# A change to a kernel

A Trainium2 kernel in raw Bass. Each change is traced through the code before it is run; then its result is given, and at the end why.

## The inputs

From the reference program:

~~~python
D_MODEL = 1024
BATCH = 1
SEQ = 512
DEPTH = 1
DEC_BATCH = 1
DEC_SEQ = 1024
PAST_LEN = 128
D_MIX = D_MODEL
A_WIDTH = D_MIX // 2
B_WIDTH = D_MIX - A_WIDTH
CHUNK = 128
A_HEADS = 4
A_HEAD_DIM = A_WIDTH // A_HEADS
POOL_WINDOWS = (2, 4, 8, 16)
B_GROUPS = len(POOL_WINDOWS)
B_GROUP_DIM = B_WIDTH // B_GROUPS
N_GROUPS = 4
EXPERTS_PER_GROUP = 8
N_EXPERTS = N_GROUPS * EXPERTS_PER_GROUP
TOP_K = 2
D_EXPERT = D_MODEL // 2
ROW_BLOCK = 128
N_MOD = 6
LN_EPS = 1e-5
ALPHA = (2.0 * DEPTH) ** 0.25
BETA = (8.0 * DEPTH) ** -0.25
kernel_name = "hybrid_sgu_pool_hmoe_encoder"
_drawn_inputs = setup_inputs
def setup_inputs(seed: int = 0) -> dict:
    key = jax.random.key(seed)
    ks = jax.random.split(key, 26)
    L = DEPTH
    def nrm(k, shape, s):
        return jax.random.normal(k, shape, jnp.float32) * s
    return {
        "x_prompt": nrm(ks[0], (BATCH, SEQ, D_MODEL), 1.0),
        "x_sample": nrm(ks[1], (DEC_BATCH, DEC_SEQ, D_MODEL), 1.0),
        "c_prompt": nrm(ks[2], (BATCH, D_MODEL), 1.0),
        "c_sample": nrm(ks[3], (DEC_BATCH, D_MODEL), 1.0),
        "w_ada": nrm(ks[4], (L, D_MODEL, N_MOD * D_MODEL), D_MODEL ** -0.5),
        "b_ada": nrm(ks[5], (L, N_MOD * D_MODEL), 0.02),
        "w_in": nrm(ks[6], (L, D_MODEL, 2 * A_WIDTH + B_WIDTH), D_MODEL ** -0.5),
        "v_norm_g": 1.0 + nrm(ks[7], (L, A_WIDTH), 0.02),
        "v_norm_b": nrm(ks[8], (L, A_WIDTH), 0.02),
        "w_spatial": nrm(ks[9], (L, A_HEADS, CHUNK, CHUNK), CHUNK ** -0.5),
        "b_spatial": 1.0 + nrm(ks[10], (L, A_HEADS, CHUNK), 0.1),
        "w_pool": nrm(ks[11], (L, B_GROUPS, B_GROUP_DIM, B_GROUP_DIM), B_GROUP_DIM ** -0.5),
        "pool_scale": 1.0 + nrm(ks[12], (L, B_WIDTH), 0.1),
        "w_out": nrm(ks[13], (L, D_MIX, D_MODEL), BETA * D_MIX ** -0.5),
        "ln1_g": 1.0 + nrm(ks[14], (L, D_MODEL), 0.02),
        "ln1_b": nrm(ks[15], (L, D_MODEL), 0.02),
        "w_route_group": nrm(ks[16], (L, D_MODEL, N_GROUPS), D_MODEL ** -0.5),
        "b_route_group": nrm(ks[17], (L, N_GROUPS), 0.01),
        "w_route_expert": nrm(ks[18], (L, D_MODEL, N_EXPERTS), D_MODEL ** -0.5),
        "b_route_expert": nrm(ks[19], (L, N_GROUPS, EXPERTS_PER_GROUP), 0.01),
        "w_gate_up": nrm(ks[20], (L, N_EXPERTS, D_MODEL, 2 * D_EXPERT), D_MODEL ** -0.5),
        "w_down": nrm(ks[21], (L, N_EXPERTS, D_EXPERT, D_MODEL), BETA * D_EXPERT ** -0.5),
        "ln2_g": 1.0 + nrm(ks[22], (L, D_MODEL), 0.02),
        "ln2_b": nrm(ks[23], (L, D_MODEL), 0.02),
    }
def setup_inputs(seed=0):
    import zlib
    import numpy as np
    out = dict(_drawn_inputs(seed))
    spreads = {}
    factors = {'v_norm_g': 5.944,
     'v_norm_b': 8.0,
     'b_route_group': 20.694,
     'b_route_expert': 13.566,
     'ln2_g': 7.961,
     'ln2_b': 8.214,
     'b_spatial': 3.036,
     'pool_scale': 2.76}
    for name, (base, spread) in spreads.items():
        noise = np.random.default_rng([zlib.crc32(name.encode()), seed]).standard_normal(out[name].shape)
        drawn = base * np.exp(spread * noise) if base else spread * noise
        out[name] = __import__('jax').numpy.asarray(drawn.astype(out[name].dtype))
    for name, factor in factors.items():
        out[name] = (out[name] * factor).astype(out[name].dtype)
    return out
~~~

## The kernel

This version passes the check below. Parts that the changes do not touch are left out, as marked.

~~~python
from contextlib import ExitStack
import concourse.bass as bass
from concourse import mybir
F32 = mybir.dt.float32
F32R = mybir.dt.float32r
I32 = mybir.dt.int32
ACT = mybir.ActivationFunctionType
ALU = mybir.AluOpType
AX = mybir.AxisListType
P = 128
D = 1024
KD = D // P
SEQS = (512, 1024)
T = sum(SEQS)
NT = T // P
SEQ_TILES = ((0, SEQS[0] // P), (SEQS[0] // P, NT))
AW = D // 2
HEADS = 4
WINDOWS = (2, 4, 8, 16)
NG = 4
EPG = 8
NE = NG * EPG
DE = D // 2
KE = DE // P
NMOD = 6
EPS = 1e-5
ALPHA = 2.0 ** 0.25
PAIRS = 2 * T
# ... lines 29 to 34 stand in the diff
ROUND = float(3 * 2 ** 22 * P)
F_SLOTS = 4
F_BANKS = 4
GU_SLOTS = 7
DN_SLOTS = 4
ADA_N = 256
CB = 2 * KD
NCOL = CB + HEADS + len(WINDOWS)
PT = 2 * P
NP = T // PT
FIRST_PAIRS, LAST_PAIRS = (0, 2), (1, 5)
EDGE = 8
HALO = 16
PW = HALO + PT + EDGE
ADA0_SLOTS = 3
WIN_SLOTS = 3
N_OPEN = 2
# ... lines 52 to 80 left out
def encoder(nc, ins, outs):
    ctx = ExitStack()
    with ctx:
# ... lines 84 to 89 left out
        class Region:
            def __init__(self, start):
                self.at = start
            def take(self, name, shape, dt=F32):
                n = 4
                for s in shape[1:]:
                    n *= s
                t = nc.alloc_sbuf_tensor_at(name, list(shape), dt, offset=self.at)
                self.at += (n + 31) // 32 * 32
                assert self.at <= top, (name, self.at - top)
                return t
# ... lines 101 to 115 left out
        assert r.at <= C0
# ... lines 117 to 120 left out
        for at in (Z0, Z0 + 16 * KB, C0 + 1312 + 40 * KB):
            ada0_raw.append(Region(at).take(f"ada0_raw{len(ada0_raw)}", [P, KD, ADA_N]))
# ... lines 123 to 137 left out
        C1 = r.at
# ... lines 139 to 146 left out
        KEPT0 = r.at
# ... lines 148 to 153 left out
        for s in range(2):
            hT_h.append(r.take(f"hT_h{s}", [P, KD, PT], F32R))
            h_raw.append(Region(r.at).take(f"h_raw{s}", [P, KD, PT]))
            hT_l.append(r.take(f"hT_l{s}", [P, KD, PT], F32R))
        XS0 = r.at
        xs = r.take("xs", [P, D])
        V0 = r.at
# ... lines 161 to 163 left out
        PB0 = r.at
        pbuf = r.take("pbuf", [P, len(WINDOWS), PW])
        AB0 = r.at
        assert PB0 == C0 + 1312 + 40 * KB
        abuf = r.take("abuf", [P, len(WINDOWS), PW])
        SP0 = r.at
        w_spT = r.take("w_spT", [P, HEADS, P])
        s_off = r.take("s_off", [P, HEADS, P])
        mod_rows = [Region(r.at - 2 * KB + KB * s).take(f"mod_rows{s}", [P, ADA_N // 4]) for s in range(2)]
# ... lines 173 to 190 left out
        assert r.at <= TOP0
# ... lines 192 to 215 left out
        iota_b = r.take("iota_b", [P, COLS])
# ... lines 217 to 220 left out
        vals = r.take("vals", [P, 2, NT])
        both = r.take("both", [P, 2, NE])
        earlier = r.take("earlier", [P, 2, NE])
# ... lines 224 to 233 left out
        blk_f = r.take("blk_f", [P, 2, 2])
        in_f = r.take("in_f", [P, 2, 2])
        assert r.at <= Z0 + 16 * KB
        r = Region(Z0)
        pick_v = r.take("pick_v", [P, 2, 2, COLS], F32R)
        pick_in = r.take("pick_in", [P, 2, 2, P], F32R)
        assert r.at <= Z0 + 8 * KB
# ... lines 241 to 254 left out
        xT_h = r.take("xT_h", [P, KD, P], F32R)
        xT_l = r.take("xT_l", [P, KD, P], F32R)
        act_s = r.take("act_s", [P, DE])
        aT_h = r.take("aT_h", [P, KE, P], F32R)
        aT_l = r.take("aT_l", [P, KE, P], F32R)
        WT0 = r.at
        x0_at = C0 + 17792
        r = Region(x0_at)
        x0T_h = r.take("x0T_h", [P, KD, P], F32R)
        x0T_l = r.take("x0T_l", [P, KD, P], F32R)
        xg0 = r.take("xg0", [P, D])
        assert x0_at >= C1 + 4 * KD * P * 4 and x0_at >= C0 + DN_SLOTS // 2 * 2 * D * 4 and r.at <= C0 + DN_SLOTS * 2 * D * 4
        r = Region(WT0 + 2 * KB)
        y_sb = r.take("y_sb", [P, D])
        g_idx = r.take("g_idx", [P, 1], I32)
        s_idx = r.take("s_idx", [P, 1], I32)
        g_idx0 = r.take("g_idx0", [P, 1], I32)
# ... lines 272 to 278 stand in the diff
        gw = r.take("gw", [P, NT])
        ex = r.take("ex", [P, NT])
        den = r.take("den", [P, NT])
        tab_neg = r.take("tab_neg", [P, COLS])
        spare = r.take("spare", [1, 1])
        assert r.at <= WT0 + 2 * KB
        iota_r = Region(r.at - 32 - COLS * 4).take("iota_r", [P, P])
        r = Region(C0)
        diag = r.take("diag", [P, 2, NT, P])
        diag_r = r.take("diag_r", [P, len(PE_TILES), P])
        ones_row = r.take("ones_row", [1, P], F32R)
        assert r.at <= C0 + DN_SLOTS // 2 * 2 * D * 4
        fin = []
        for at in (W0 + 16 * KB, W0 + (8 * GU_SLOTS + 16) * KB):
            r = Region(at)
            fin += [r.take(f"fin{len(fin)}", [P, D]) for _ in range(NT // 2)]
            assert r.at == at + 24 * KB
# ... lines 296 to 312 left out
        assert r.at <= W0 + 2 * GU_SLOTS * 2 * D * 4
# ... lines 314 to 318 left out
        assert r.at <= W0 + 2 * GU_SLOTS * 2 * D * 4 + DN_SLOTS // 2 * 2 * D * 4 and 2 * (NE - 1) % DN_SLOTS == DN_SLOTS // 2
# ... lines 320 to 329 left out
        assert r.at <= C0 + 44 * KB
        ps = [ctx.enter_context(nc.psum_tensor(f"bank{b}", [P, 512], F32)) for b in range(8)]
        mod_d = nc.dram_tensor("mod_rows", (2, NMOD * D), F32).ap()
        h2_d = nc.dram_tensor("h2_rows", (1 + T, D), F32).ap()
        x1_d = nc.dram_tensor("x1_rows", (T, D), F32).ap()
# ... lines 335 to 346 left out
        S = {n: sem(n) for n in (
# ... lines 348 to 357 left out
            " logit_made logit_read lT_made lT_copied"
            " rt_consts sel_ready ranked rank_read pick_ready picked tab_ready eid_ready list_pe list_dve w_act"
# ... lines 360 to 388 left out
        def _(sp):
# ... lines 390 to 578 left out
            for t in range(NT):
# ... lines 580 to 582 left out
                for part in ((slice(0, 512), slice(512, D)) if t == 0 else (slice(0, D),)):
                    sp.dma_start(y0[s][:, part], y_d[bass.ds(t * P, P), part]).then_inc(y_loaded[s] if part.start == 0 else S["y_half"], 16)
                    sp.dma_start(y1[s][:, part], y_d[bass.ds(T + t * P, P), part]).then_inc(y_loaded[s] if part.start == 0 else S["y_half"], 16)
# ... lines 586 to 589 left out
        def _(pool):
# ... lines 591 to 614 left out
            def routing_consts():
# ... lines 616 to 622 left out
                for dst, pattern, at, step in ((iota_c[:], [[-1, P]], 0, 0), (iota_b[:], [[P, COLS]], 0, 0), (iota_p[:], [[0, 1]], 0, 1), (tiles128[:], [[P, EBLK]], 0, 0),
                                               (rev[:], [[-1, NE]], NE, 0), (first_row[:], [[T, NE]], 0, 0),
                                               (vals[:, 0, :], [[P, NT]], 1, 1), (vals[:, 1, :], [[-P, NT]], -1, -1)):
                    nc.gpsimd.iota(dst, pattern=pattern, base=at, channel_multiplier=step,
# ... lines 627 to 644 left out
            pool.wait_ge(S["tab_ready"], 1)
            pool.wait_ge(S["h2_stored"], 16 * NT)
            pool.wait_ge(S["x1_ready"], NT)
            def column(i):
                return pool.value_load(block_c[0:1, bass.ds(i, 1)], min_val=0, max_val=COLS - 1)
            def gather_first():
                nc.gpsimd.tensor_copy(g_idx0[:], table_g[:, 0:1]).then_inc(S["idx_ready"], 1)
                pool.wait_ge(S["idx_ready"], 1)
                nc.gpsimd.indirect_dma_start(out=xg0[:], out_offset=None, in_=h2_d,
                                             in_offset=bass.IndirectOffsetOnAxis(ap=g_idx0[:, 0:1], axis=0)).then_inc(S["gathered0"], 16)
            def gather(i):
                if not (isinstance(i, int) and i == 1):
                    pool.wait_ge(S["gathered"], 16 * (i - 1))
                    pool.wait_ge(S["xgT_made"], i)
                nc.gpsimd.tensor_copy(g_idx[:], table_g[:, bass.ds(column(i), 1)]).then_inc(S["idx_ready"], 1)
                pool.wait_ge(S["idx_ready"], i + 1)
                pool.sem_inc(S["pool_carrier"], 1)
# ... lines 662 to 668 stand in the diff
                                             in_=y_sb[:], in_offset=None, bounds_check=PAIRS - 1,
                                             oob_is_err=False).then_inc(S["y_scattered"], 16)
                nc.gpsimd.iota(iota_r[:], pattern=[[1, P]], base=0, channel_multiplier=0,
                               allow_small_or_imprecise_dtypes=True).then_inc(S["rt_consts"], 1)
            def scatter(i):
                pool.wait_ge(S["y_scattered"], 16 * i + 16)
                nc.gpsimd.tensor_copy(s_idx[:], table_s[:, bass.ds(column(i), 1)]).then_inc(S["y_idx"], 1)
                pool.wait_ge(S["y_idx"], i + 1)
                pool.wait_ge(S["y_ready"], i + 2)
                pool.sem_inc(S["pool_carrier"], 1)
                nc.gpsimd.indirect_dma_start(out=y_d, out_offset=bass.IndirectOffsetOnAxis(ap=s_idx[:, 0:1], axis=0),
                                             in_=y_sb[:], in_offset=None, bounds_check=PAIRS - 1,
                                             oob_is_err=False).then_inc(S["y_scattered"], 16)
            gather_first()
            pool.wait_ge(S["eid_ready"], 1)
            gather(1)
            n_blocks = pool.value_load(block_n[0:1, 0:1], min_val=NE, max_val=MAXBLK)
            last_block = pool.value_load(block_n[0:1, 1:2], min_val=NE - 1, max_val=MAXBLK - 1)
# ... lines 687 to 692 stand in the diff
            scatter(0)
            with pool.Fori(2, last_block) as i:
                gather(i + 2)
                scatter(i - 1)
            scatter(last_block - 1)
            pool.wait_ge(S["gathered"], 16 * n_blocks)
            pool.sem_inc(S["pool_carrier"], 1)
            for t in range(NT):
                if t < NT - 1:
                    pool.wait_ge(S["f_stats"], 2 * t + 2)
                    st.done(nc.gpsimd.tensor_scalar(f_varr[:, t:t + 1], f_sqsum[:, t:t + 1], 1.0 / D, EPS, ALU.mult, ALU.add))
                    st.sync()
                else:
                    pool.wait_ge(S["f_stats"], 2 * NT + 1)
                nc.gpsimd.tensor_tensor(f_rstd[:, t:t + 1], f_varr[:, t:t + 1], half_neg[:], ALU.pow).then_inc(S["f_rstd_made"], 1)
        @block.scalar
        def _(act):
# ... lines 710 to 718 left out
            def high_h(t):
                half = slice(t % 2 * P, (t % 2 + 1) * P)
# ... lines 721 to 727 left out
            def high_win(k):
                act.wait_ge(win_loaded[k % WIN_SLOTS], 16 * (k // WIN_SLOTS + 1))
                for part in ((slice(0, AW), slice(AW, 3 * AW)) if k == 0 else (slice(0, 3 * AW),)):
# ... lines 731 to 868 left out
            def high_aT(i):
                act.wait_ge(S["aT_e_made"], i + 1)
                nc.scalar.activation(aT_h[:], ps[4][:].rearrange("p (k m) -> p k m", k=KE), ACT.Copy).then_inc(S["aT_h_made"], 1)
# ... lines 872 to 928 left out
                    act.wait_ge(S["g2_added"], 16)
                silu(i)
                if not first:
                    high_xT(i + 1)
                with act.If(e < e_next):
                    high_gu(e_next, 3)
                if first:
                    for c in range(2):
                        high_dn(0, c)
                else:
                    with act.If(expert_of(i - 1) < e):
                        for c in range(2):
                            high_dn(e, c)
                    take_y(i - 1)
                high_aT(i)
            expert_block(0, first=True)
            expert_block(1)
# ... lines 946 to 952 stand in the diff
                        last = nc.scalar.activation(diag[:, c, t, :], ident[:], ACT.Copy, scale=wts[:, c, t:t + 1])
                last.then_inc(S["w_act"], 1)
            make_diag(0, N_DIAG)
            act.wait_ge(S["list_dve"], 8)
            act.wait_ge(S["dn_used"], 2 * last_block + 2)
            for b in range(2):
                nc.scalar.activation(last_h[:, 512 * b:512 * (b + 1)], ps[2 + b][:], ACT.Copy, scale=last_w[:, 0:1]).then_inc(S["w_act"], 1)
            act.wait_ge(S["last_loaded"], 64)
            nc.scalar.activation(bias_h[:], ln2_b[0:1, :], ACT.Copy).then_inc(S["w_act"], 1)
            make_diag(N_DIAG, NT)
            def f_store(t, lo=0, hi=D):
                q = 0 if t < SEQ_TILES[0][1] else 1
                nc.scalar.dma_start(y_out[q][bass.ds((t - SEQ_TILES[q][0]) * P, P), lo:hi], fin[t][:, lo:hi]).then_inc(S["f_stored"], 16)
            def f_copy(t):
                i = PE_TILES.index(t)
                for b in range(2):
                    act.wait_ge(S["f_summed"], 2 * i + b + 1)
# ... lines 970 to 991 left out
        def _(dve):
            st = Steps(dve, S["dve_steps"], S["dve_carrier"])
            nv = nc.vector
            def step(ins):
                st.done(ins)
                st.sync()
# ... lines 998 to 1012 left out
            def low_win(k):
                dve.wait_ge(S["win_h_made"], k + 2)
                part = slice(AW if k == 0 else 0, 3 * AW)
# ... lines 1016 to 1059 left out
            for part in (slice(0, HALO), slice(HALO + PT, PW)):
                st.done(nv.memset(pbuf[:, :, part], 0.0))
            st.sync()
            def modulate(t):
                q, half = 0 if t < SEQ_TILES[0][1] else 1, slice(t % 2 * P, (t % 2 + 1) * P)
# ... lines 1065 to 1069 left out
            def low_h(t):
                half = slice(t % 2 * P, (t % 2 + 1) * P)
# ... lines 1072 to 1084 left out
            def gate_u(i):
                dve.wait_ge(S["off_ready"], 1)
                dve.wait_ge(S["s_made"], i + 1)
                for h in range(HEADS):
                    c = slice(h % 2 * PT, (h % 2 + 1) * PT)
# ... lines 1090 to 1096 left out
            def pool_p(i):
# ... lines 1098 to 1107 left out
                for e, here, first in ((0, i in FIRST_PAIRS, 0), (1, i in LAST_PAIRS, PT - EDGE)):
                    if here:
                        for g, w in enumerate(WINDOWS):
                            c = slice(first + HALO - w // 2, first + HALO - w // 2 + EDGE)
                            st.done(nv.tensor_tensor(abuf[:, g, c], abuf[:, g, c], edge_w[:, e, g, :], ALU.mult))
                        st.sync()
                        for g, w in enumerate(WINDOWS):
                            c = slice(first + HALO - w // 2, first + HALO - w // 2 + EDGE)
                            st.done(nv.tensor_tensor(abuf[:, g, c], abuf[:, g, c], pbuf[:, g, first + HALO:first + HALO + EDGE], ALU.subtract))
                for g, w in enumerate(WINDOWS):
                    c = slice(lo + HALO - w // 2, hi + HALO - w // 2)
# ... lines 1119 to 1210 left out
            def logits_out(t):
                dve.wait_ge(S["logit_made"], t + 1)
                nv.tensor_tensor(logits[:, t, :], ps[5][:, 0:NG + NE] if t == NT - 1 else ps[6][:, 2 * P:2 * P + NG + NE], router_b[:], ALU.add).then_inc(S["logit_read"], 1)
            def first_max(dst, tmp, mx, src, n, how=ALU.is_equal):
# ... lines 1215 to 1217 left out
                step(nv.tensor_reduce(em[:], tmp, AX.X, ALU.max))
                step(nv.tensor_tensor(dst, tmp, em[:, :, None].to_broadcast([P, 2, n]), how))
            def select(j):
                a, b = 2 * j, 2 * j + 2
                G, E = logits[:, a:b, 0:NG], logits[:, a:b, NG:NG + NE]
                dve.wait_ge(S["logit_read"], b)
# ... lines 1224 to 1226 left out
                step(nv.tensor_reduce(gm[:], G, AX.X, ALU.max))
                first_max(g_b[:], g_b[:], gm, G, NG, ALU.not_equal)
                step(nv.scalar_tensor_tensor(e2[:].rearrange("p t (g e) -> p t g e", g=NG), g_b[:, :, :, None].to_broadcast([P, 2, NG, EPG]), -FAR,
                                             E.rearrange("p t (g e) -> p t g e", g=NG), ALU.mult, ALU.add))
                step(nv.tensor_reduce(v12[:, 0, a:b], e2[:], AX.X, ALU.max))
                first_max(oh[:, 0], e_t[:], v12[:, 0, a:b], e2[:], NE)
                step(nv.scalar_tensor_tensor(e2[:], oh[:, 0], -2 * FAR, e2[:], ALU.mult, ALU.add))
                step(nv.tensor_reduce(v12[:, 1, a:b], e2[:], AX.X, ALU.max))
                first_max(oh[:, 1], e_t[:], v12[:, 1, a:b], e2[:], NE)
                nv.tensor_tensor(both[:], oh[:, 0], oh[:, 1], ALU.add).then_inc(S["sel_ready"], 1)
                dve.wait_ge(S["sel_ready"], 2 * j + 1)
                nv.tensor_tensor(earlier[:, 1, :], earlier[:, 0, :], both[:, 0, :], ALU.add).then_inc(S["sel_ready"], 1)
                dve.wait_ge(S["sel_ready"], 2 * j + 2)
            def places(j):
                dve.wait_ge(S["ranked"], j + 1)
                nv.tensor_tensor(pos[:], ps[4][:, 0:2 * NE].rearrange("p (t e) -> p t e", t=2),
                                 first_row[:, None, :].to_broadcast([P, 2, NE]), ALU.add).then_inc(S["rank_read"], 1)
                dve.wait_ge(S["rank_read"], j + 1)
                step(nv.tensor_tensor(prod[:], oh[:], pos[:, None, :, :].to_broadcast([P, 2, 2, NE]), ALU.mult))
                step(nv.tensor_reduce(slot_f[:], prod[:], AX.X, ALU.add))
                step(nv.tensor_scalar(slot_r[:], slot_f[:], 0.5 - P // 2, ROUND, ALU.add, ALU.add))
                st.done(nv.tensor_scalar(blk_f[:], slot_r[:], ROUND, None, ALU.subtract))
                step(nv.scalar_tensor_tensor(in_f[:], slot_r[:], ROUND, slot_f[:], ALU.subtract, ALU.subtract))
            def picks(j):
                if j >= 1:
# ... lines 1252 to 1260 stand in the diff
                q = 0 if t < SEQ_TILES[0][1] else 1
                second(t, q)
                if t == 2:
                    logits_out(0)
                if t < NT - 2:
                    low_z(t + 2, t % 2, t // 2 + 1)
                else:
                    if t == NT - 1:
                        places(4)
                if t == 0:
                    edge_out(NP - 1, 6, 2)
                    dve.wait_ge(S["rt_consts"], 11)
                h2_out(t, q)
                if t == NT - 1:
                    picks(4)
                    logits_out(t - 1)
                x1_out(t)
                if t == 1:
                    gain_first(1)
                    gain_last(1)
                if 2 <= t < NT - 1:
                    logits_out(t - 1)
                    if t % 2 == 0:
                        select(t // 2 - 1)
                    else:
                        places((t - 3) // 2)
                        picks((t - 3) // 2)
            logits_out(NT - 1)
            select(5)
            nv.tensor_tensor(total[:], earlier[:, 1, :], both[:, 1, :], ALU.add).then_inc(S["list_dve"], 1)
            places(5)
            picks(5)
            dve.wait_ge(S["list_pe"], 1)
# ... lines 1294 to 1302 stand in the diff
            st.done(nv.tensor_reduce(le_n[:], ended[:], AX.X, ALU.add))
            step(nv.tensor_tensor(ended_at[:], ended[:], end, ALU.mult))
            st.done(nv.tensor_reduce(le_at[:], ended_at[:], AX.X, ALU.max))
            st.done(nv.tensor_copy(block_n[:, 0:1], ps[5][0:1, NE:NE + 1]))
            st.done(nv.tensor_copy(block_n[:, 2:3], ps[5][0:1, NE - 1:NE]))
            st.done(nv.tensor_scalar(block_n[:, 1:2], ps[5][0:1, NE:NE + 1], -1.0, None, ALU.add))
            step(nv.tensor_scalar(e_col[:, 0:1], le_n[:], float(NE - 1), None, ALU.min))
            step(nv.tensor_tensor(since[:], iota_p[0:TAB, :], le_at[:], ALU.subtract))
            step(nv.scalar_tensor_tensor(e_col[:, 1:2], e_col[:, 0:1], float(EBLK), since[:], ALU.mult, ALU.add))
            nv.tensor_scalar(e_col[:, 1:2], e_col[:, 1:2], float(COLS - 1), None, ALU.min).then_inc(S["list_dve"], 1)
            step(nv.tensor_reduce(gmax[:], logits[:, :, 0:NG], AX.X, ALU.max))
            st.done(nv.tensor_tensor(g_a[:], logits[:, :, 0:NG], gmax[:, :, None].to_broadcast([P, NT, NG]), ALU.subtract))
            st.sync()
            nv.tensor_tensor(ex[:], v12[:, 1, :], v12[:, 0, :], ALU.subtract).then_inc(S["list_dve"], 1)
            dve.wait_ge(S["list_pe"], 3)
            st.done(nv.tensor_copy(block_e[:], ps[5][0:1, 0:TAB]))
            nv.tensor_copy(block_c[:], ps[5][0:1, TAB:2 * TAB]).then_inc(S["eid_ready"], 1)
            st.sync()
            def low_gu(e, c):
                dve.wait_ge(S["gu_split_h"], 4 * e + c + 1)
                nv.tensor_tensor(gu_slot(gu_l, e, c), gu_slot(gu_raw, e, c), gu_slot(gu_h, e, c).bitcast(F32), ALU.subtract).then_inc(S["gu_split_l"], 1)
# ... lines 1324 to 1330 left out
                nv.tensor_tensor(act_s[:], ps[6 if isinstance(i, int) and i == 0 else 1][:], act_s[:], ALU.mult).then_inc(S["act_ready"], 1)
            def low_aT(i):
                dve.wait_ge(S["aT_h_made"], i + 1)
                nv.tensor_tensor(aT_l[:], ps[4][:].rearrange("p (k m) -> p k m", k=KE), aT_h[:].bitcast(F32), ALU.subtract).then_inc(S["aT_l_made"], 1)
            def low_x0T():
                dve.wait_ge(S["x1_ready"], NT)
                for b in range(2):
                    dve.wait_ge(S["xT_h_made"], b + 1)
                    nv.tensor_tensor(x0T_l[:, 4 * b:4 * b + 4, :], ps[2 + b][:].rearrange("p (k m) -> p k m", k=4),
                                     x0T_h[:, 4 * b:4 * b + 4, :].bitcast(F32), ALU.subtract).then_inc(S["xT_l_made"], 1)
            def low_xT(i):
                dve.wait_ge(S["xT_h_made"], i + 2)
                bank = 0 if isinstance(i, int) and i == 1 else 2
                for b in range(2):
                    last = nv.tensor_tensor(xT_l[:, 4 * b:4 * b + 4, :], ps[bank + b][:].rearrange("p (k m) -> p k m", k=4),
                                            xT_h[:, 4 * b:4 * b + 4, :].bitcast(F32), ALU.subtract)
                last.then_inc(S["xT_l_made"], 1)
# ... lines 1348 to 1360 stand in the diff
                step(nv.tensor_scalar(tab_u[:], v, 0.0, NO_ROW, ALU.is_equal, ALU.mult))
                nv.scalar_tensor_tensor(table_s[:], tab_neg[:], -1.0, tab_u[:], ALU.add, ALU.add).then_inc(S["tab_ready"], 1)
            def weights():
                dve.wait_ge(S["w_act"], 1)
                st.done(nv.tensor_reduce(gw[:], g_a[:], AX.X, ALU.add))
                step(nv.tensor_scalar(den[:], ex[:], 1.0, None, ALU.add))
                step(nv.tensor_tensor(den[:], den[:], gw[:], ALU.mult))
                step(nv.reciprocal(wts[:, 0, :], den[:]))
                nv.tensor_tensor(wts[:, 1, :], wts[:, 0, :], ex[:], ALU.mult).then_inc(S["tab_ready"], 1)
            def expert_block(i, first=False, second=False):
                e, e_next = expert_of(i), expert_of(i + 1)
                with dve.If(e < e_next):
                    for c in range(1 if first else 2 if second else 3):
                        low_gu(e_next, c)
                if first:
                    low_xT(1)
                    with dve.If(e < e_next):
                        for c in (1, 2):
                            low_gu(e_next, c)
                gate(i)
                if first:
                    scatter_table()
                else:
                    low_xT(i + 1)
                if second:
                    with dve.If(e < e_next):
                        low_gu(e_next, 2)
                with dve.If(e < e_next):
                    low_gu(e_next, 3)
# ... lines 1390 to 1410 left out
            last_col = dve.value_load(block_c[0:1, bass.ds(last_block, 1)], min_val=0, max_val=COLS - 1)
# ... lines 1412 to 1414 left out
            step(nv.tensor_scalar(last_i[:, 1:2], last_s, 7, None, ALU.logical_shift_right))
            step(nv.tensor_copy(last_f[:], last_i[:]))
            dve.wait_ge(S["rt_consts"], 12)
            nv.tensor_scalar(row_sel[:], iota_r[:], last_f[:, 0:1], None, ALU.is_equal).then_inc(S["list_dve"], 1)
            step(nv.tensor_scalar(col_sel[:], iota_r[:, 0:2 * NT], last_f[:, 1:2], None, ALU.is_equal))
            step(nv.tensor_tensor(tile_sel[:], col_sel[:, 0:NT], col_sel[:, NT:2 * NT], ALU.add))
# ... lines 1421 to 1432 left out
            for b in range(2):
                c = slice(512 * b, 512 * (b + 1))
# ... lines 1435 to 1439 left out
            def f_residual(t):
# ... lines 1441 to 1443 left out
                for b in range(2):
                    dve.wait_ge(S["y_summed"], 2 * t + b + 1)
                    c = slice(512 * b, 512 * (b + 1))
# ... lines 1447 to 1470 left out
        def _(pe):
            mm = nc.tensor.matmul
            def warm(bank, n):
                for _ in range(n):
                    mm(ps[bank][:, 0:P], ident[:], ident[:], start=True, stop=True)
            def three(out, lh, ll, rh, rl, start, stop):
                mm(out, lh, rh, start=start, stop=False)
                mm(out, lh, rl, start=False, stop=False)
                return mm(out, ll, rh, start=False, stop=stop)
# ... lines 1480 to 1483 left out
            def chunk(bank, j, part, k, s, start, stop):
                out, c = ps[bank + j // 2][:, j % 2 * PT:(j % 2 + 1) * PT], slice(part * AW + j * P, part * AW + (j + 1) * P)
                mm(out, win_h[:, k, c], hT_h[s][:, k, :], start=start, stop=False)
                mm(out, win_h[:, k, c], hT_l[s][:, k, :], start=False, stop=False)
                return mm(out, win_l[:, k, c], hT_h[s][:, k, :], start=False, stop=stop)
            def v_part(half, k, s, start, stop):
                c, m = slice(AW, 2 * AW), slice(half * P, (half + 1) * P)
                return three(ps[4 + half][:], hT_h[s][:, k, m], hT_l[s][:, k, m], win_h[:, k, c], win_l[:, k, c], start, stop)
            def ada0_mm(k):
# ... lines 1493 to 1502 left out
                for kk in range(KD):
                    for j in range(4):
                        last = mm(ps[6 + k % 2][32 * j:32 * j + 2, 0:w], c_cols[:, kk, :], ada0_raw[slot][:, kk, j * w:(j + 1) * w],
                                  start=kk == 0, stop=kk == KD - 1)
                last.then_inc(S["ada_made"], 1)
            def mod_columns(k):
                pe.wait_ge(S["mod_row"], k + 1)
                for a in range(2):
                    pick_rows = ident[0:98, :].rearrange("p (c a m) -> p a c m", c=2, a=2)[:, a, :, 0:2]
                    last = mm(ps[6 + k % 2][64 * a:64 * (a + 1), 0:4], mod_rows[k % 2][0:98, :], pick_rows, start=True, stop=True)
# ... lines 1513 to 1520 left out
            def late_mm(i, where):
                if (i, where) in POINTS:
# ... lines 1523 to 1525 left out
                    for kk in range(KD):
                        for j in range(4):
                            last = mm(ps[POINT_BANK[where]][32 * j:32 * j + 2, 0:w], c_cols[:, kk, :], ada_raw[slot][:, kk, j * w:(j + 1) * w],
                                      start=kk == 0, stop=kk == KD - 1)
                    last.then_inc(S["late_made"], 1)
            def spatial(i):
                pe.wait_ge(S["v_normed"], 2 * i + 2)
                for h in range(HEADS):
                    for a in range(2):
                        c = h % 2 * PT + a * P
                        last = mm(ps[4 + h // 2][:, c:c + P], v_sb[:, a, h * P:(h + 1) * P], w_spT[:, h, :], start=True, stop=True)
                last.then_inc(S["s_made"], 1)
            def spatial_weights(j):
# ... lines 1539 to 1544 left out
                elif j == 1:
                    pe.wait_ge(S["wspT_ready"], 1)
                    mm(ps[5][0:1, :], half_neg[:], w_spT[:].rearrange("p h q -> p (h q)"), start=True, stop=True).then_inc(S["rowsum_made"], 1)
                elif j == 2:
                    pe.wait_ge(S["rowsum_ready"], 1)
                    pe.wait_ge(S["sp_rows_loaded"], 32)
                    for h in range(HEADS):
                        last = mm(ps[4][:, h * P:(h + 1) * P], sp_l[:, h * P:(h + 1) * P], sp_r[:, h * P:(h + 1) * P], start=True, stop=True)
# ... lines 1553 to 1555 left out
            def w_pool_mm(i):
                pe.wait_ge(S["pooled"], i + 1)
                lo = pooled_from(i)
                for g, w in enumerate(WINDOWS):
                    c = g % 2 * PT + EDGE
                    last = mm(ps[6 + g // 2][:, c + lo:c + PT - EDGE], w_pool[:, g, :], abuf[:, g, lo + HALO - w // 2:PT - EDGE + HALO - w // 2], start=True, stop=True)
                last.then_inc(S["b_made"], 1)
            def edge_mm(bank):
                for g, w in enumerate(WINDOWS):
                    last = mm(ps[bank][:, g * EDGE:(g + 1) * EDGE], w_pool[:, g, :], abuf[:, g, PT - EDGE + HALO - w // 2:PT + HALO - w // 2], start=True, stop=True)
# ... lines 1566 to 1569 left out
            warm(6, 8)
            warm(7, 8)
# ... lines 1572 to 1579 left out
            warm(5, 9)
# ... lines 1581 to 1682 left out
            def route(t):
                pe.wait_ge(S["h2T_copied"], t + 1)
                if 1 <= t < NT - 1:
                    pe.wait_ge(S["logit_read"], t)
                for k in range(KD):
                    last = mm(ps[5][:, 0:NG + NE] if t == NT - 1 else ps[6][:, 2 * P:2 * P + NG + NE], h2T[:, k, :], router_w[:, k, :], start=k == 0, stop=k == KD - 1)
                last.then_inc(S["logit_made"], 1)
            def route_parts(t):
                pe.wait_ge(S["h2T_copied"], t + 1)
                pe.wait_ge(S["logit_read"], t)
                for k in range(KD):
                    g = k % 2 * P // 2
                    last = mm(ps[6][g:g + NG + NE, 0:P], router_w[:, k, :], h2T[:, k, :], start=k < 2, stop=k >= KD - 2)
                last.then_inc(S["lT_made"], 1)
            def route_sum(t):
                pe.wait_ge(S["lT_copied"], t - 1)
                mm(ps[6][:, 2 * P:2 * P + NG + NE], lT[0:P // 2 + NG + NE, :], fold[0:P // 2 + NG + NE, :], start=True, stop=True).then_inc(S["logit_made"], 1)
            def rank(j):
                out = ps[4][:, 0:2 * NE]
                pe.wait_ge(S["h2T_copied"], min(2 * j + 3, NT))
                pe.wait_ge(S["sel_ready"], 2 * j + 2)
                mm(out, tri[:], both[:].rearrange("p t e -> p (t e)"), start=True, stop=False)
                mm(out, ones[:], earlier[:].rearrange("p t e -> p (t e)"), start=False, stop=True).then_inc(S["ranked"], 1)
            def pick(j):
# ... lines 1707 to 1713 stand in the diff
                pe.wait_ge(S["res_ready"], NT - 1)
                for n in range(n0, n1):
                    b, k = n // KD, n % KD
                    last = mm(ps[b][0:2, :], c_cols[:, k, :], g2_raw[b][:, k, :], start=k == 0, stop=k == KD - 1)
                if n1 == 2 * KD:
                    last.then_inc(S["g2_made"], 1)
            pe.wait_ge(S["u_gelu"], 2 * NP)
            for b in range(2):
                mix_half(0, b, first=True)
            spatial(NP - 1)
            pe.wait_ge(S["b_copied"], NP - 1)
            w_pool_mm(NP - 1)
            mix_half(1, 0)
            pe.wait_ge(S["b_copied"], NP)
            edge_mm(6)
            mix_half(1, 1)
            for t in range(2, NT):
# ... lines 1731 to 1739 left out
                if t >= 5 and t % 2 == 1:
                    pick((t - 5) // 2)
                mix_half(t, 1)
                if t == 2:
                    pe.wait_ge(S["fb_copied"], 2)
                    route(0)
                h2_transposes(t - 1)
            g2_part(0, 1)
            rank(4)
            route(NT - 2)
            g2_part(1, 4)
            h2_transposes(NT - 1)
            g2_part(4, 5)
            route(NT - 1)
            pick(4)
            g2_part(5, 8)
            rank(5)
# ... lines 1757 to 1763 stand in the diff
            pe.wait_ge(S["list_dve"], 3)
# ... lines 1765 to 1770 stand in the diff
                if isinstance(i, int) and i == 0:
                    x = xg0
                    pe.wait_ge(S["gathered0"], 16)
                else:
                    pe.wait_ge(S["gathered"], 16 * i)
                if isinstance(i, int) and i == 1:
                    bank = 0
                    pe.wait_ge(S["g2_row"], 2)
                elif isinstance(i, int) and i == 2:
                    pe.wait_ge(S["xT_l_made"], 2)
                elif not (isinstance(i, int) and i == 0):
                    pe.wait_ge(S["xT_l_made"], i + 1)
                for k in range(KD):
                    last = nc.tensor.transpose(ps[bank + k // 4][:, (k % 4) * P:(k % 4 + 1) * P], x[:, k * P:(k + 1) * P], ident[:])
                last.then_inc(S["xgT_made"], 1)
            def gate_up_first():
                for c in range(4):
# ... lines 1788 to 1791 left out
                    for b in range(2):
                        n = slice(512 * b, 512 * (b + 1))
# ... lines 1794 to 1799 left out
            def gate_up(i, e, chunks=range(4)):
# ... lines 1801 to 1804 left out
                for c in chunks:
                    pe.wait_ge(S["gu_split_l"], 4 * e + c + 1)
                    w_h, w_l = gu_slot(gu_h, e, c), gu_slot(gu_l, e, c)
                    for b in range(2):
                        n = slice(512 * b, 512 * (b + 1))
# ... lines 1810 to 1813 left out
            def a_transposes_e(i):
# ... lines 1815 to 1817 left out
                for k in range(KE):
                    last = nc.tensor.transpose(ps[4][:, k * P:(k + 1) * P], act_s[:, k * P:(k + 1) * P], ident[:])
                last.then_inc(S["aT_e_made"], 1)
            def down(i, e, halves=range(2)):
                pe.wait_ge(S["aT_l_made"], i + 1)
                pe.wait_ge(S["y_ready"], i + 1)
                for c in halves:
                    pe.wait_ge(S["dn_split_l"], 2 * e + c + 1)
                    w_h, w_l = dn_slot(dn_h, e, c), dn_slot(dn_l, e, c)
                    for b in range(2):
                        n = slice(512 * b, 512 * (b + 1))
                        for k in range(2):
                            kk = 2 * c + k
                            last = three(ps[5 + b][:], aT_h[:, kk, :], aT_l[:, kk, :], w_h[:, k, n], w_l[:, k, n], kk == 0, kk == KE - 1)
                    last.then_inc(S["dn_used"], 1)
            def down_last():
                pe.wait_ge(S["aT_h_made"], last_block + 1)
                pe.wait_ge(S["dn_split_l"], 2 * NE - 1)
                w_h, w_l = dn_slot(dn_h, NE - 1, 0), dn_slot(dn_l, NE - 1, 0)
                for b in range(2):
                    n = slice(512 * b, 512 * (b + 1))
                    for k in range(2):
                        mm(ps[2 + b][:], aT_h[:, k, :], w_h[:, k, n], start=k == 0, stop=False)
                        mm(ps[2 + b][:], aT_h[:, k, :], w_l[:, k, n], start=False, stop=False)
                pe.wait_ge(S["aT_l_made"], last_block + 1)
                for b in range(2):
                    n = slice(512 * b, 512 * (b + 1))
                    for k in range(2):
                        last = mm(ps[2 + b][:], aT_l[:, k, :], w_h[:, k, n], start=False, stop=False)
                last.then_inc(S["dn_used"], 1)
            def expert_of(i):
                return pe.value_load(block_e[0:1, bass.ds(i, 1)], min_val=0, max_val=NE - 1)
            x_transposes(0)
            warm(6, 10)
            pe.wait_ge(S["eid_ready"], 1)
            n_blocks = pe.value_load(block_n[0:1, 0:1], min_val=NE, max_val=MAXBLK)
            last_block = pe.value_load(block_n[0:1, 1:2], min_val=NE - 1, max_val=MAXBLK - 1)
            gate_up_first()
            e_second = expert_of(1)
            gate_up(1, e_second, range(2))
            a_transposes_e(0)
            gate_up(1, e_second, range(2, 4))
            x_transposes(2)
            down(0, 0)
            a_transposes_e(1)
            with pe.Fori(2, last_block) as i:
                e_before, e = expert_of(i - 1), expert_of(i)
                gate_up(i, e)
                x_transposes(i + 1)
                down(i - 1, e_before)
                a_transposes_e(i)
            gate_up(last_block, NE - 1)
            e_before = expert_of(last_block - 1)
            down(last_block - 1, e_before, (0,))
# ... lines 1872 to 1877 left out
            mm(ps[7][:, 0:2 * NT], row_selT[:], wts[:].rearrange("p c t -> p (c t)"), start=True, stop=True).then_inc(S["list_pe"], 1)
            w_h, w_l = dn_slot(dn_h, NE - 1, 1), dn_slot(dn_l, NE - 1, 1)
            pe.wait_ge(S["dn_split_l"], 2 * NE)
            for b in range(2):
                n = slice(512 * b, 512 * (b + 1))
# ... lines 1883 to 1887 left out
            def ahead_high(t, b):
                mm(ps[2 * t + b][:], onehot[:, t, :], last_h[:, 512 * b:512 * (b + 1)], start=True, stop=False)
            def ahead_low(t, b):
                mm(ps[2 * t + b][:], onehot[:, t, :], last_l[:, 512 * b:512 * (b + 1)], start=False, stop=False)
# ... lines 1892 to 1902 left out
            for t in range(NT):
# ... lines 1904 to 1909 left out
                for b in range(2):
                    n = slice(512 * b, 512 * (b + 1))
                    if t + b == 1 and b == 1:
                        pe.wait_ge(S["y_half"], 32)
                    mm(ps[bank + b][:], diag[:, 0, t, :], y0[slot][:, n], start=not ahead, stop=False)
                    last = mm(ps[bank + b][:], diag[:, 1, t, :], y1[slot][:, n], start=False, stop=ahead)
                    if not ahead:
                        mm(ps[bank + b][:], onehot[:, t, :], last_h[:, n], start=False, stop=False)
                        last = mm(ps[bank + b][:], onehot[:, t, :], last_l[:, n], start=False, stop=True)
                    last.then_inc(S["y_summed"], 1)
            for i, t in enumerate(PE_TILES):
                pe.wait_ge(S["list_dve"], 11)
                pe.wait_ge(S["f_gated"], t + 1)
                for b in range(2):
                    n, out = slice(512 * b, 512 * (b + 1)), ps[2 * (t % F_BANKS) + b][:]
                    mm(out, ones_row[:], bias_h[:, n], start=True, stop=False)
                    mm(out, ones_row[:], bias_l[:, n], start=False, stop=False)
                pe.wait_ge(S["f_diag"], i + 1)
                pe.wait_ge(S["f_gained"], t + 1)
                for b in range(2):
                    n, out = slice(512 * b, 512 * (b + 1)), ps[2 * (t % F_BANKS) + b][:]
                    mm(out, diag_r[:, i, :], fin[t][:, n], start=False, stop=True).then_inc(S["f_summed"], 1)
# ... lines 1932 to 1935 left out
def kernel(**inputs):
# ... lines 1937 to 1941 left out
    for name in INPUTS:
        a = np.ascontiguousarray(inputs[name])
        arrays[f"in_{name}"] = a
        ins[name] = nc.dram_tensor(f"in_{name}", a.shape, mybir.dt.from_np(a.dtype), kind="ExternalInput").ap()
# ... lines 1946 to 1949 left out
~~~

## The check

Each version is built for the chip and then run in the instruction-level simulator with its race detector on. The run must end, and the outputs must be finite and agree with the reference within bounds. A version can fail by a data race, a semaphore race, a deadlock, NaN or inf, wrong values, a read of memory that it has not written, or a refusal by the build. The simulator fills memory that was never written with NaN and refuses most reads of bytes that still belong to an earlier tile.

## Change 1, to the kernel above

~~~diff
--- before.py
+++ after.py
@@ -29,6 +29,7 @@
 MAXBLK = (PAIRS + NE * P) // P
 TAB = MAXBLK + 2
 EBLK = T // P
+FIRST = 2 * (T // P)
 COLS = NE * EBLK
 NO_ROW = 4096.0
 FAR = 1e30
@@ -272,7 +273,8 @@
         table_g = r.take("table_g", [P, COLS], I32)
         table_s = r.take("table_s", [P, COLS], I32)
         assert r.at <= TOP0
-        tab_u = Region(r.at - COLS * 4).take("tab_u", [P, COLS])
+        tab_v = Region(r.at - COLS * 4).take("tab_v", [P, COLS])
+        tab_u = Region(WT0 - KE * P * 4).take("tab_u", [P, COLS])
         r = Region(WT0)
         g_a = r.take("g_a", [P, NT, NG])
         gmax = r.take("gmax", [P, NT])
@@ -662,7 +664,7 @@
                 nc.gpsimd.indirect_dma_start(out=xg[:], out_offset=None, in_=h2_d,
                                              in_offset=bass.IndirectOffsetOnAxis(ap=g_idx[:, 0:1], axis=0)).then_inc(S["gathered"], 16)
             def clear_last():
-                pool.wait_ge(S["tab_ready"], 2)
+                pool.wait_ge(S["tab_ready"], 3)
                 st.done(nc.gpsimd.tensor_copy(s_idx[:], table_s[:, bass.ds(column(last_block), 1)]))
                 st.sync()
                 nc.gpsimd.indirect_dma_start(out=y_d, out_offset=bass.IndirectOffsetOnAxis(ap=s_idx[:, 0:1], axis=0),
@@ -687,6 +689,7 @@
             pool.wait_ge(S["g2_row"], 2)
             nc.gpsimd.dma_start(mod_d[:, 5 * D:], g2_rows[:], accum_op=ALU.add).then_inc(S["g2_added"], 16)
             st.done(pool.memset(y_sb[:], 0.0))
+            pool.wait_ge(S["tab_ready"], 2)
             gather(2)
             clear_last()
             gather(3)
@@ -946,7 +949,7 @@
             with act.Fori(2, last_block) as i:
                 expert_block(i)
             expert_last()
-            act.wait_ge(S["tab_ready"], 3)
+            act.wait_ge(S["tab_ready"], 4)
             def make_diag(first, end):
                 for t in range(first, end):
                     for c in range(2):
@@ -1252,9 +1255,11 @@
                     dve.wait_ge(S["picked"], j)
                 nv.tensor_tensor(pick_in[:], iota_c[:, None, None, :].to_broadcast([P, 2, 2, P]),
                                  in_f[:, :, :, None].to_broadcast([P, 2, 2, P]), ALU.is_equal).then_inc(S["pick_ready"], 1)
+                pick_cols(j, slice(0, FIRST if j == 5 else COLS))
+            def pick_cols(j, n):
                 for c in range(2):
                     for t in range(2):
-                        nv.tensor_scalar(pick_v[:, c, t, :], iota_b[:], blk_f[:, c, t:t + 1], vals[:, c, 2 * j + t:2 * j + t + 1],
+                        nv.tensor_scalar(pick_v[:, c, t, n], iota_b[:, n], blk_f[:, c, t:t + 1], vals[:, c, 2 * j + t:2 * j + t + 1],
                                          ALU.is_equal, ALU.mult).then_inc(S["pick_ready"], 1)
             dve.wait_ge(S["a_ready"], NP)
             for t in range(NT):
@@ -1294,9 +1299,13 @@
             step(nv.tensor_tensor(full[:], ps[5][0:NE, 0:EBLK], tiles128[0:NE, :], ALU.is_gt))
             step(nv.tensor_reduce(nblk[:], full[:], AX.X, ALU.add))
             nv.tensor_scalar(nblk_w[:], nblk[:].to_broadcast([NE, TAB]), 1.0, None, ALU.max).then_inc(S["list_dve"], 1)
+            def gather_table(n):
+                step(nv.tensor_copy(tab_neg[:, n], ps[7][:, n]))
+                step(nv.tensor_tensor(tab_v[:, n], ps[6][:, n], tab_neg[:, n], ALU.add))
+                step(nv.tensor_scalar(tab_neg[:, n], tab_v[:, n], -1.0, None, ALU.mult))
+                nv.tensor_tensor(table_g[:, n], tab_v[:, n], tab_neg[:, n], ALU.max).then_inc(S["tab_ready"], 1)
             dve.wait_ge(S["picked"], 6)
-            step(nv.tensor_scalar(tab_neg[:], ps[7][:, 0:COLS], -1.0, None, ALU.mult))
-            nv.tensor_tensor(table_g[:], ps[7][:, 0:COLS], tab_neg[:], ALU.max).then_inc(S["tab_ready"], 1)
+            gather_table(slice(0, FIRST))
             dve.wait_ge(S["list_pe"], 2)
             end = ps[5][0:TAB, 1:NE + 1]
             step(nv.tensor_scalar(ended[:], end, iota_p[0:TAB, 0:1], None, ALU.is_le))
@@ -1348,13 +1357,15 @@
             n_blocks = dve.value_load(block_n[0:1, 0:1], min_val=NE, max_val=MAXBLK)
             def expert_of(i):
                 return dve.value_load(block_e[0:1, bass.ds(i, 1)], min_val=0, max_val=NE - 1)
-            for c in range(2):
-                low_gu(0, c)
+            pick_cols(5, slice(FIRST, COLS))
+            low_gu(0, 0)
+            dve.wait_ge(S["picked"], 7)
+            gather_table(slice(FIRST, COLS))
             low_x0T()
-            for c in range(2, 4):
+            for c in range(1, 4):
                 low_gu(0, c)
             def scatter_table():
-                v = ps[7][:, 0:COLS]
+                v = tab_v[:]
                 st.done(nv.tensor_tensor(tab_neg[:], v, tab_neg[:], ALU.max))
                 step(nv.tensor_scalar(tab_u[:], v, 0.0, float(T), ALU.is_lt, ALU.mult))
                 step(nv.tensor_tensor(tab_neg[:], tab_neg[:], tab_u[:], ALU.add))
@@ -1707,7 +1718,13 @@
                 for c in range(2):
                     for t in range(2):
                         pe.wait_ge(S["pick_ready"], 5 * j + 2 * c + t + 2)
-                        last = mm(ps[7][:, 0:COLS], pick_in[:, c, t, :], pick_v[:, c, t, :], start=j + c + t == 0, stop=j == 5 and c + t == 2)
+                        last = mm(ps[7][:, 0:COLS], pick_in[:, c, t, :], pick_v[:, c, t, :], start=j + c + t == 0, stop=j == 4 and c + t == 2)
+                last.then_inc(S["picked"], 1)
+            def pick_last(n, ready):
+                for c in range(2):
+                    for t in range(2):
+                        pe.wait_ge(S["pick_ready"], ready + 2 * c + t + 1)
+                        last = mm(ps[6][:, n], pick_in[:, c, t, :], pick_v[:, c, t, n], start=c + t == 0, stop=c + t == 2)
                 last.then_inc(S["picked"], 1)
             def g2_part(n0, n1):
                 pe.wait_ge(S["g2_loaded"], 32)
@@ -1757,7 +1774,8 @@
             pe.wait_ge(S["list_dve"], 1)
             mm(ps[5][0:NE, 0:EBLK], total[:], ones[:, 0:EBLK], start=True, stop=True).then_inc(S["list_pe"], 1)
             g2_part(8, 10)
-            pick(5)
+            pe.wait_ge(S["logit_read"], NT - 1)
+            pick_last(slice(0, FIRST), 26)
             pe.wait_ge(S["list_dve"], 2)
             mm(ps[5][0:TAB, 0:NE + 1], nblk_w[:], tri[0:NE, 0:NE + 1], start=True, stop=True).then_inc(S["list_pe"], 1)
             g2_part(10, 13)
@@ -1765,6 +1783,8 @@
             for v in range(2):
                 last = mm(ps[5][0:1, v * TAB:(v + 1) * TAB], e_col[:, v:v + 1], ident[0:TAB, 0:TAB], start=True, stop=True)
             last.then_inc(S["list_pe"], 1)
+            pe.wait_ge(S["tab_ready"], 1)
+            pick_last(slice(FIRST, COLS), 30)
             g2_part(13, 16)
             def x_transposes(i):
                 x, bank = xg, 2
~~~

### Trace

1. The hunks, in order.
   - `FIRST = 2 * (T // P)`: T = 1536, so FIRST = 24. EBLK = 12, COLS = 384, TAB = 58.
   - `tab_v` takes the bytes of `table_s`. `tab_u` moves to `WT0 - KE * P * 4`, the bytes of `aT_l`.
   - `clear_last` waits for `tab_ready` 3, `gather(2)` is preceded by a wait for 2, and ACT waits for 4.
   - `picks(5)` fills only columns 0:24 of `pick_v`. `pick_cols` can fill the rest later.
   - `gather_table(n)` reads ps[7] and ps[6] and writes `tab_neg`, `tab_v` and `table_g`. It is called for 0:24 and later for 24:384.
   - DVE order becomes `pick_cols(5, rest)`, `low_gu(0, 0)`, the wait for `picked` 7, `gather_table(rest)`, `low_x0T()`, and `low_gu(0, 1..3)`.
   - `scatter_table` reads `tab_v` instead of ps[7].
   - The ps[7] accumulation ends at j == 4. `pick_last` writes the j = 5 part into ps[6] in two column ranges, before and after a PE wait for `tab_ready` 1.

2. Do the counts of `pick_ready` and `picked` agree? Each `picks(j)` gives 1 + 4 increments, so j = 0..5 gives 30. `pick_last(slice(0, FIRST), 26)` waits for 27, 28, 29 and 30, which are the four increments of `picks(5)` after `pick_in`. The later `pick_cols` gives 31 to 34, and `pick_last(slice(FIRST, COLS), 30)` waits for 31 to 34. `picked` is 5 after j = 4, then 6, then 7; DVE waits for 6 and 7. The counts match.

3. Do the `tab_ready` counts agree? The first `gather_table` gives 1, the second 2, `scatter_table` 3 and `weights` 4. The changed waits for 2, 3 and 4 fit. `gather_first` waits for 1 and reads column 0. `gather(1)` runs with 1 as well: `nblk_w` is at least 1 for each expert, so block 1 is column 1 or column 12, both below 24. Block 2 can reach column 24, and the new pool wait for 2 stands before `gather(2)`. No unwritten column is read.

4. Can the new waits form a cycle? PE waits for `tab_ready` 1, which DVE gives after `picked` 6, already issued by PE. PE's second `pick_last` needs `pick_cols(5, rest)`. DVE reaches that after `eid_ready`, which needs `list_pe` 3, issued by PE before this wait. Pool's wait for `tab_ready` 2 needs `picked` 7, which needs neither `gather(2)` nor `clear_last`. The printed lines show no cycle.

5. Are the moved buffers sound? `tab_v` has 384 * 4 = 1536 bytes, exactly `table_s`. `scatter_table` last reads `v` in the `is_equal` step, which is synchronised before `table_s` overwrites it. `tab_u` uses 1536 of the 2048 bytes of `aT_l`. `scatter_table` comes after `gate(0)` and before the remaining body of the block on DVE, and `low_aT(0)` waits for `aT_h_made`. The call site of `low_aT` is left out. Whether `xg` overlaps `pick_v`, `iota_b` or `blk_f`, now read later, is decided by left-out lines.

6. Is the ps[6] bank free when the first `pick_last` writes it? Routing logits for t up to 10 used columns 256:292 there. `logits_out(t)` reads them and increments `logit_read`; the new PE wait is `logit_read` >= 11. The last tile uses ps[5]. This entry is guarded.

7. Is the value accumulation right across the split? In ps[7], start occurs at j = c = t = 0, and the remaining matmuls accumulate. In ps[6], start occurs at c = t = 0 for each range. The Trainium skill states that such a start clears bits for the whole bank and quadrants but leaves unwritten data, so the second range does not damage 0:24; in any case `tab_ready` 1 shows that DVE has finished reading 0:24. `tensor_tensor(tab_v, ps[6], tab_neg)` has one PSUM tensor input, which is legal. The sum and its absolute value reproduce the former table.

8. Who writes ps[6] after the second `pick_last`, and what orders that writer after the DVE read? The next PE lines are `g2_part(13, 16)`, then `x_transposes(0)`, then `warm(6, 10)`, then `pe.wait_ge(S["eid_ready"], 1)`. `warm` performs ten `mm(ps[bank][:, 0:P], ident[:], ident[:], start=True, stop=True)`, so it overwrites ps[6][:, 0:128]. The DVE reader is `step(nv.tensor_tensor(tab_v[:, n], ps[6][:, n], tab_neg[:, n], ALU.add))` with n = 24:384. Columns 24:128 are shared, and so is the whole bank.

9. Could a PE wait between close this? `g2_part` waits for `g2_loaded` and `res_ready`, neither tied to the second table. `x_transposes(0)` waits only for `gathered0` 16. That comes from `gather_first`, which needs `tab_ready` 1, `h2_stored`, `x1_ready` and its index copy. None needs `tab_ready` 2. The `eid_ready` wait stands after `warm`, and DVE raises it before `pick_cols(5, rest)` anyway. PE therefore has no edge from the DVE read of ps[6] to `warm`.

10. A trip with values: PE finishes the second `pick_last` and raises `picked` to 7. DVE may still be in `low_gu(0, 0)`. It must next copy ps[7], synchronise, and only then read ps[6]. Meanwhile PE can pass `gathered0`, since `tab_ready` 1 came much earlier, and write identity products into columns 0:128. Columns 24:127 then hold 1 and 0 in place of the j = 5 contribution. If both run together, the Trainium skill describes the PE write with the VectorE read in one bank and quadrant as a collision.

11. Does the later user have protection? `gate(0)` reads ps[6], so `gate_up_first` also writes that bank. Its initial waits are left out, so its protection is undecided. This does not affect `warm`, which is printed in full and precedes it.

12. Weighing: the semaphore totals, column ranges and the two-part sum close. The placement of `xg` remains unseen. The ps[6] conflict is fixed by printed lines: DVE reads 24:384 after `picked` 7, while `warm(6, 10)` writes 0:128 with no wait for `tab_ready` 2. It is unordered on every schedule, and a race detector should report it ahead of any damaged table. The forecast is a data race.

Verdict before the run: it fails with a data race (chance of passing: 4 in 100).

### Result

The version failed with a data race.

~~~text
PsumBankConflict: PSUM bank conflict (core 0): DVE READ(bank6) and the earlier PE WRITE(bank6) both use PSUM bank 6, partitions 0-31, and nothing orders them: the earlier instruction is PE instruction #3156 and engine DVE is only synchronized with PE instructions through #3141.
Prior Instruction I-7850 :  PE Matmult out=[dt.float32@bank6_set:[[512, 128], [1, 128]]] in=[dt.float32@ident_82_set:[[128, 128], [1, 128]], dt.float32@ident_82_set:[[128, 128], [1, 128]]] start_tensor_calc=True stop_tensor_calc=True tile_size=(128, 128) tile_position=(0, 0) 
Current Instruction I-3641 : DVE TensorTensor wait:S[dve_steps]>=361 out=[dt.float32@tab_v_187_set+24:[[384, 128], [1, 360]]] in=[dt.float32@bank6_set+24:[[512, 128], [1, 360]], dt.float32@tab_neg_194_set+24:[[384, 128], [1, 360]]] op=AluOpType.add  update:S[dve_steps]++1
~~~

## Trying a fix

Step 8 names this fault. PE instruction #3156, writing `bank6` columns 0:128 from `ident`, is one of `warm(6, 10)`; DVE I-3641 is the second `gather_table` sum, reading 360 columns from 24. PE needs `tab_ready` 2 before `warm`, which likely covers `gate_up_first` too.

~~~diff
--- before.py
+++ after.py
@@ -1869,4 +1869,5 @@
                 return pe.value_load(block_e[0:1, bass.ds(i, 1)], min_val=0, max_val=NE - 1)
             x_transposes(0)
+            pe.wait_ge(S["tab_ready"], 2)
             warm(6, 10)
             pe.wait_ge(S["eid_ready"], 1)
~~~

`tab_ready` 2 follows the synchronised read of ps[6], so every later PE write of that bank is ordered after it. No cycle is visible: DVE needs `picked` 7 and `gu_split_h` 1, neither printed as needing `warm`. The increment to 3 follows DVE's increment to 2. The remaining risk is left-out placement: `xg` or a weight slot may cover `pick_v`, `iota_b` or `blk_f`, which are now read later. Chance of passing: 73 in 100.

The patched version failed with a data race.

~~~text
RaceCondition: Single-core race (core 0)
WRITE(aT_l_177) without proper synchronization with prior op READ(tab_u_188) which is DVE instruction #706, but this WRITE is only synchronized with DVE instructions through #705.
Prior Instruction I-3743 : DVE TensorScalarPtr wait:S[dve_steps]>=367 out=[dt.int32@table_s_186_set:[[384, 128], [1, 384]]] in=[dt.float32@tab_neg_194_set:[[384, 128], [1, 384]], -1, dt.float32@tab_u_188_set:[[384, 128], [1, 384]]] op0=AluOpType.add reverse0=False op1=AluOpType.add reverse1=False apply_transpose=False is_tensor_scalar_addr=False is_scalar_tensor_tensor=True is_tensor_tensor_scan=False negate_second_output=False  update:S[tab_ready]++1
[cut]
~~~

### A second try, on top of the first

The first fault is gone: `gather_table` passes, and a fault that it hid now shows. DVE #706, I-3743, ends `scatter_table` by reading `tab_u`; the WRITE to `aT_l` is synchronised only through #705. The message is cut before the writer; `low_aT`, likely for block 0, is the only printed one. Change 1 set this off by placing `tab_u` at `WT0 - KE * P * 4`, the start of `aT_l`. The earlier steps raise `dve_steps`, but #706 raises `tab_ready`, on which DVE does not wait. `aT_h_made` 1 follows `act_ready` from `gate(0)`, which comes before the table is built, and program order alone is not accepted. DVE must wait for #706: two `gather_table` calls make its increment the third. A wait inside `scatter_table` protects every later writer and keeps the placement.

~~~diff
--- before.py
+++ after.py
@@ -1372,4 +1372,5 @@
                 step(nv.tensor_scalar(tab_u[:], v, 0.0, NO_ROW, ALU.is_equal, ALU.mult))
                 nv.scalar_tensor_tensor(table_s[:], tab_neg[:], -1.0, tab_u[:], ALU.add, ALU.add).then_inc(S["tab_ready"], 1)
+                dve.wait_ge(S["tab_ready"], 3)
             def weights():
                 dve.wait_ge(S["w_act"], 1)
~~~

The wait counts both `gather_table` increments and that of #706, so the read of `tab_u` is complete before DVE goes on to `low_aT`. It depends only on instructions DVE has already issued, so it adds no cycle, and the increment to 4 in `weights` likely comes later on the same engine. What remains is another overlap, such as `xg` or a weight slot, in lines left out. Chance of passing: 85 in 100.

The patched version passed the check.

The pass confirms both orderings; it was not run on a chip. The first try ran the first wait alone, and the second fault was then reported. The patch cures both faults but gives up the warm-up's overlap with the second table. "PE needs `tab_ready` 2 before `warm`" is too strong: as far as the printed lines show, bank 4 is free there, so `warm` could write that bank instead. A write of bank 6 by `gate_up_first` would still need an order of its own. "Every later writer" is sure only for writers on DVE; one on another engine must itself be ordered after `tab_ready` 3. The PE wait does cover `gate_up_first`, which PE issues later; only that it writes bank 6 is inferred, from `gate(0)`. That the writer cut from the second message is `low_aT`, and that `aT_h_made` 1 follows `act_ready` from `gate(0)`, rest in part on left-out lines.

## Why change 1 failed

The Trainium skill's PSUM page requires order between a TensorE write and a VectorE read in one bank and quadrant. Before the change the table stayed in bank 7, and bank 6 had been emptied before `list_dve` 1.

The second rule is the race detector's: here DVE needs a wait or an explicit drain after the read of `tab_u` before it writes `aT_l` over its bytes. Formerly `tab_u` lay in `table_s`.

On a chip, overlapping bank accesses raise an error and wrong reads; columns 24:128 could hold identity values.

The trace in hindsight. Steps 8 to 10 decided the first fault and hold. Step 5 missed the second: it noted that `tab_u` takes `aT_l`'s bytes and that `low_aT(0)` waits for `aT_h_made`, but that wait does not cover the last read in `scatter_table`. The failing run stopped before it; the first try exposed it. Step 5's question about `xg` met no objection in the patched version. Step 11's question stays open, because the added PE wait stands before `gate_up_first` and orders it whatever its own waits are.

To carry over. When a result moves into a PSUM bank believed free, list every access that another engine makes to the same quadrants of that bank, warm-up matmuls included, and find what orders each against the write and the reads of the result; one wait may cover several. When a buffer moves onto another's bytes, find what orders its first write after the other's earlier uses, and the other's next write after its last read, on the same engine too.
